# A change to a kernel

A Trainium2 kernel in raw Bass. Each change is traced through the code before it is run; then its result is given, and at the end why.

## The inputs

From the reference program:

~~~python
D_MODEL = 1024
BATCH = 1
SEQ = 256
DEPTH = 2
M_HEADS = 4
M_HEAD_DIM = 256
M_WIDTH = M_HEADS * M_HEAD_DIM
M_CHUNK = 128
CONV_WIDTH = 5
ATT_SLOTS = 8
ATT_HEAD_DIM = 64
ATT_PATTERNS = ((128, 1), (512, 4), (2048, 16))
N_PATTERNS = 3
ATT_HEADS = ATT_SLOTS * N_PATTERNS
ATT_WIDTH = ATT_HEADS * ATT_HEAD_DIM
ATT_OUT = ATT_SLOTS * ATT_HEAD_DIM
D_FF = -(-8 * D_MODEL // (3 * 256)) * 256
DN_ALPHA = (2 * DEPTH) ** 0.25
DN_BETA = (8 * DEPTH) ** -0.25
LN_EPS = 1e-5
NEG = -1e30
IN_SECTIONS = (2 * M_WIDTH, M_WIDTH, M_WIDTH, 4 * M_HEADS, 3 * ATT_WIDTH, 2 * D_MODEL)
N_IN = sum(IN_SECTIONS)
CTX_LEN = 256
GRID_W = 64
N_MIXERS = 4
MLP_HIDDEN = 4 * D_MODEL
N_MOD = 6
NORM_EPS = 1e-6
NEG_INF = -1e30
ATTN_HEADS = 16
ATTN_KV_HEADS = 4
ATTN_GROUP = ATTN_HEADS // ATTN_KV_HEADS
HEAD_DIM = D_MODEL // ATTN_HEADS
WINDOW = 128
ATTN_BLOCK = 128
ROPE_BASE = 10000.0
ROPE_AXIS_DIM = HEAD_DIM // 2
ROPE_FREQS = ROPE_AXIS_DIM // 2
GLA_HEADS = 4
GLA_VAL_DIM = D_MODEL
def setup_inputs(seed=0):
    out = dict(first_inputs(seed))
    for name, value in second_inputs(seed + 1).items():
        if name != "x":
            out[name + "_2"] = value
    return out
def setup_inputs(seed=0):
    import zlib
    import numpy as np
    out = dict(_drawn_inputs(seed))
    spreads = {}
    factors = {'conv_w': 5.326,
     'conv_b': 58.199,
     'gn_w': 8.0,
     'b_ada': 5.21,
     'g_pre_mix_2': 4.575,
     'g_post_mix_2': 6.206,
     'g_pre_mlp_2': 6.005,
     'g_post_mlp_2': 6.824,
     'attn_sink_2': 8.0,
     'gla_gate_bias_2': 3.632,
     'gla_g_norm_2': 40.021}
    for name, (base, spread) in spreads.items():
        noise = np.random.default_rng([zlib.crc32(name.encode()), seed]).standard_normal(out[name].shape)
        drawn = base * np.exp(spread * noise) if base else spread * noise
        out[name] = jnp.asarray(drawn.astype(out[name].dtype))
    for name, factor in factors.items():
        out[name] = (out[name] * factor).astype(out[name].dtype)
    return out
~~~

## The kernel

This version passes the check below. Parts that the changes do not touch are left out, as marked.

~~~python
import concourse.bass as bass
import concourse.mybir as mybir
import numpy as np
from contextlib import ExitStack
F32 = mybir.dt.float32
ALU = mybir.AluOpType
ACT = mybir.ActivationFunctionType
AX = mybir.AxisListType
P = 128
D = 1024
KD = D // P
T = 256
NT = T // P
DEPTH = 2
PW = 512
# ... lines 16 to 28 left out
COL_V = 2 * M_WIDTH
COL_O = COL_V + M_WIDTH
COL_GATE = COL_O + M_WIDTH
COL_A = COL_GATE + 4 * M_HEADS
# ... lines 33 to 39 stand in the diff
ADA_SLOTS = 2
ADA_LATER = [8 + i for i in range(16)]
ADA_EARLY = (4, 8)
START_ORDER = [0, 4, 1, 5, 2, 6, 3, 7]
WIDE = KH * PW
HEADS_PER_ADA = 4
ADA_TAIL = list(range(20, 24))
ADA_NEXT = list(range(8))
# ... lines 48 to 59 left out
    for half in range(2):
# ... lines 61 to 65 left out
G_HEADS, G_DK, G_DV, G_CHUNK, G_TAU = 4, 128, 256, 64, 16.0
MLP = 4 * D
MT = MLP // P
# ... lines 69 to 75 left out
def half_panels():
    return [(l, w, k0 + h, min(KH, k - h), c0, cols) for l, w, k0, k, c0, cols in PANELS for h in range(0, k, KH)]
def second_constants():
# ... lines 79 to 91 left out
    attn = [rot, np.cos(ang), np.sin(ang), band]
    k, q = i[:, None], i[None, :]
    same = (k // G_CHUNK) == (q // G_CHUNK)
    gla = [same & (k <= q), (k // G_CHUNK) < (q // G_CHUNK), same & (k >= q), (k // G_CHUNK) > (q // G_CHUNK)]
# ... lines 96 to 102 left out
def first_constants():
# ... lines 104 to 114 left out
    for tt in range(NT):
        rows = tc[tt * P:tt * P + P]
        for g, (win, dil) in enumerate(PATTERNS):
# ... lines 118 to 125 left out
def memory(sizes):
    at, out = 0, {}
    for name, n in sizes:
        out[name] = at
        at += n
# ... lines 131 to 137 stand in the diff
                   ("STAT", 32), ("GATE", 288), ("UT", KD * T), ("QK", 16 * T), ("SIG", KD * T), ("AQ", 12 * T),
                   ("AK", 12 * T), ("VM", NT * M_WIDTH), ("VA", NT * A_WIDTH), ("WORK", 12 * T)])
M2, ARENA2 = memory([("X", 4 * D), ("SM2", 384), ("UT2", KD * 2 * T), ("GT2", 32 * 2 * T + 320)])
M2 = {k: v + M["H"] for k, v in M2.items()}
ARENA = max(ARENA, ARENA2 + M["H"])
STAGES = [*(f"layer {l}" for l in range(DEPTH)), "attn", "gla"]
def minis(n):
    return [(h, s) for h in range(M_HEADS) for s, lag in ((3, 5), (2, 4), (1, 3), (0, 1)) if n == 2 * h + lag]
class Progress:
    phase = ""
    def __init__(self, engine, marks):
        self.engine, self.marks, self.count, self.phase_now = engine, marks, 0, ""
    def step(self, name=None):
        self.count += 1
        if name is not None:
            self.marks[Progress.phase, self.engine, name] = self.count
        return 1
    def drained(self, key):
        if key is None:
            return self.step()
        self.marks[Progress.phase, "drainer", key] = self.engine
        return self.step(key + " drained")
    def at(self, name):
        return self.marks.get((Progress.phase, self.engine, name), 1)
    def start(self, phase):
        self.over()
        Progress.phase, self.count, self.phase_now = phase, 0, phase
# ... lines 165 to 169 left out
def program(nc, a, out, marks):
    with ExitStack() as ctx:
        def sem(name):
            return ctx.enter_context(nc.semaphore(name))
        arena = ctx.enter_context(nc.sbuf_tensor("arena", [P, ARENA], F32))
        banks = [ctx.enter_context(nc.psum_tensor(f"bank{i}", [P, 512], F32)) for i in range(8)]
        pe_of, act_of, dve_of = ({s: sem(f"{e}_done {s}") for s in STAGES} for e in ("pe", "act", "dve"))
        rows1_in, rows2_in = sem("rows1_in"), sem("rows2_in")
        panel_in = [sem(f"panel{i}_in") for i in range(RING)]
        panels_free = sem("panels_free")
        ada_in = [sem(f"ada{i}_in") for i in range(ADA_SLOTS)]
        start_in = [sem(f"start{q}_in") for q in ADA_NEXT]
# ... lines 182 to 187 left out
        PE, AC, DV = (Progress(n, marks) for n in ("pe", "act", "dve"))
        def area(start, *shape):
            n = int(np.prod(shape))
            v = arena[:, start:start + n]
            if len(shape) == 1:
                return v
            names = "abcd"[:len(shape)]
            return v.rearrange(f"p ({' '.join(names)}) -> p {' '.join(names)}", **dict(zip(names, shape)))
        ring = area(M["RING"], RING, KH, PW)
# ... lines 197 to 208 left out
        H = area(M["H"], NT, D)
# ... lines 210 to 259 left out
        dg_next = area(M["CST"] + 6 * P + 2 * T, 4, P)
# ... lines 261 to 266 left out
        X = area(M2["X"], 4, D)
        sm = M2["SM2"]
        sink8 = area(sm, HEADS)
        ssq = area(sm + 16, 2, 4)
# ... lines 271 to 278 left out
        UT2 = area(M2["UT2"], KD, 2 * T)
        G0 = M2["GT2"]
# ... lines 281 to 308 left out
        def aux(at):
            return area(at, D), area(at + D, 4, P), area(at + D + 4 * P, 2, PW), area(at + 2 * D + 4 * P, D)
        def flat2(x):
            return x.rearrange("p a b -> p (a b)")
        def start_panel(q):
            n = START_ORDER.index(q)
            if n == 0:
                return area(M["CROW"] + CK, 2, CK)
            return area(M["QK"] + (n - 1) * 2 * CK if n < 6 else M["VA"] + (n - 6) * 2 * CK, 2, CK)
        def slot(n, k, cols):
            if cols == WIDE:
                return ring[:, n % RING, :, :].rearrange("p a b -> p (a b)").unsqueeze(1)
            return ring[:, n % RING, :k, :cols]
        def half_source(job, q):
            return a["w_ada"][job, q * HP:q * HP + HP, :].rearrange("(c p) k -> p c k", p=P)
        def settled(engine, stage):
# ... lines 325 to 332 stand in the diff
        @block.tensor
        def _(pe):
            st = {"next": 0, "tenant": {}, "held": set(), "panel": 0, "free": 0}
            def open_tile(key):
                b = st["next"]
                while b in st["held"]:
                    b = (b + 1) % 8
                st["next"] = (b + 1) % 8
                if b in st["tenant"]:
                    drained(*st["tenant"][b])
                st["tenant"][b] = key, Progress.phase
                marks[Progress.phase, "bank", key] = b
                return banks[b]
            def mm(out, lhsT, rhs, start=True, stop=True, done=None, t=False):
                if t:
                    ins = nc.tensor.transpose(out, lhsT, rhs)
                else:
                    ins = nc.tensor.matmul(out, lhsT, rhs, start=start, stop=stop)
                if done:
                    ins.then_inc(pe_done, PE.step(done + " full"))
                elif st["free"]:
                    ins.then_inc(panels_free, st["free"])
                    st["free"] = 0
            def panel(k=KD):
                w = []
                for h in range(0, k, KH):
                    n = st["panel"]
                    st["panel"] += 1
                    pe.wait_ge(panel_in[n % RING], 16 * (n // RING + 1))
                    w += [ring[:, n % RING, i, :] for i in range(min(KH, k - h))]
                return w
            def wide():
                n = st["panel"]
                st["panel"] += 1
                pe.wait_ge(panel_in[n % RING], 16 * (n // RING + 1))
                return ring[:, n % RING, :, :].rearrange("p a b -> p (a b)")
            def release(w):
                st["free"] += -(-len(w) // KH)
            def drained(key, stage=None):
                stage = stage or Progress.phase
                who = marks.get((stage, "drainer", key))
                if who == "act":
                    pe.wait_ge(act_of[stage], AC.of(stage, key + " drained"))
                if who == "dve":
                    pe.wait_ge(dve_of[stage], DV.of(stage, key + " drained"))
# ... lines 378 to 437 left out
            for l in range(DEPTH):
                PE.start(f"layer {l}")
                stage = f"layer {l}"
# ... lines 441 to 447 left out
                tiles = []
# ... lines 449 to 475 left out
                for p in range(4):
                    w = panel()
                    for n in range(2):
                        feature_tiles(f"QK {2 * p + n}", w, n, UT)
                        if p == 0 and n == 1:
# ... lines 481 to 483 left out
                            jobs = [[(upper, 0)], [(ones, 0), (upper, 1)], [(lower, 0), (ones, 1)], [(lower, 1)]]
# ... lines 485 to 507 left out
                def scores(u):
# ... lines 509 to 511 left out
                    for tt in range(NT):
                        keys = [f"SC {2 * u + e} {tt}" for e in range(2)]
                        tiles = [open_tile(k) for k in keys]
# ... lines 515 to 529 left out
                def values(u):
# ... lines 531 to 538 left out
                    steps = [(0, 0, 0, T), (0, 1, 0, T)] + [(g, tt, tt * P, P) for g in (1, 2) for tt in range(NT)]
# ... lines 540 to 601 left out
                for p in range(6):
                    w1, w3 = panel(), None
                    for n in range(2 if p < 5 else 1):
                        feature_tiles(f"W1 {j}", w1, n, UT)
                        w3 = w3 or panel()
# ... lines 607 to 610 left out
                for p in range(2):
                    keys = [f"W2 {p} {tt}" for tt in range(NT)]
                    tiles = [open_tile(k) for k in keys]
# ... lines 614 to 624 left out
                    if p == 0 and l == DEPTH - 1:
                        for j in range(4):
                            key = f"C {j}"
                            ps = open_tile(key)
                            pe.wait_ge(dve_done, DV.at("dg C"))
# ... lines 630 to 633 left out
            def normed_transposes(tag, dg, tiles_):
                per = 4 // tiles_
                for j in range(KD // per):
                    key = f"{tag} {j}"
                    ps = open_tile(key)
                    for e in range(per):
                        for tt in range(tiles_):
                            pe.wait_ge(dve_done, DV.at(f"dg {tag} {tt}"))
# ... lines 642 to 650 left out
            def mlp(tag, tiles_, extra):
                wide = tiles_ * P
                j = 0
                per = 4 // tiles_
                for p in range(MLP // PW):
                    w = panel()
                    for n in range(4 // per):
                        key = f"{tag} in {j}"
                        ps = open_tile(key)
                        for e in range(per):
                            for i in range(KD):
                                c = (n * per + e) * P
                                mm(ps[:, e * wide:e * wide + wide], w[i][:, c:c + P], UT2[:, i, :wide], start=(i == 0),
                                   stop=(i == KD - 1), done=key if e == per - 1 and i == KD - 1 else None)
                        extra(j)
                        j += 1
                    release(w)
                hid = GT2 if tiles_ == 4 else GT2n
                for p in range(2):
                    keys = [f"{tag} out {p} {tt}" for tt in range(tiles_)]
                    tiles = [open_tile(k) for k in keys]
                    for kg in range(MT // KD):
                        w = panel()
                        if p == 0 and kg == 0:
                            pe.wait_ge(act_done, AC.at(f"{tag} hidden"))
                        for tt in range(tiles_):
                            for i in range(KD):
                                k = KD * kg + i
# ... lines 679 to 684 stand in the diff
            def keys_values(key, w, t0):
                ps = open_tile("K" + key)
                for j in range(2):
                    for k in range(KD):
                        mm(ps[:, j * T:j * T + T], w[k][:, j * P:j * P + P], UT2[:, k, t0:t0 + T], start=(k == 0),
# ... lines 690 to 692 left out
                for e in range(2):
                    for k in range(KD):
                        mm(ps[:, e * T:e * T + T], UT2[:, k, t0 + e * P:t0 + e * P + P], w[k][:, T:2 * T], start=(k == 0),
                           stop=(k == KD - 1), done="V" + key if e and k == KD - 1 else None)
                yield
            w_kv = panel()
            pe.wait_ge(act_of[last], AC.of(last, "C 3 drained"))
            context = keys_values("C", w_kv, T)
            next(context)
            for tt in range(NT):
                pe.wait_ge(dve_done, DV.at(f"dg X {tt}"))
# ... lines 704 to 740 left out
            def scores(t):
                pe.wait_ge(dve_done, DV.at(f"rope {t}"))
                for tt in range(2):
                    keys = [f"SL {t} {e} {tt}" for e in range(2)]
                    tiles = [open_tile(k) for k in keys]
# ... lines 746 to 749 left out
                tiles = [open_tile(k) for k in keys]
# ... lines 751 to 819 left out
            w_o[1] = panel()
# ... lines 821 to 823 left out
            release(w_o[0])
            mixed(1, 0, range(7, 8), w_o[1])
            for tt in range(1, 4):
                mixed(1, tt, range(8), w_o[1])
            release(w_o[1])
            st["held"].clear()
# ... lines 830 to 840 stand in the diff
            normed_transposes("X", dg_next, 4)
            for j in range(8):
                drained(f"X {j}")
            def gz_(h):
# ... lines 845 to 850 left out
            for p in range(2):
                w = panel()
                for n in range(2):
                    feature_tiles(f"GG {2 * p + n}", w, n, UT2[:, :, :T])
# ... lines 855 to 951 left out
        def _(act):
            def func(out, x, f, **kw):
                return nc.scalar.activation(out, x, f, **kw)
# ... lines 955 to 1009 left out
            for l in range(DEPTH):
                AC.start(f"layer {l}")
                stage = f"layer {l}"
# ... lines 1013 to 1108 left out
                act.dma_start(rows[:, :, :].rearrange("p a b -> p (a b)"),
                              a["ln_mid"][l].partition_broadcast(P)).then_inc(rows2_in, 16)
# ... lines 1111 to 1135 left out
                if l == DEPTH - 1:
                    act.dma_start(area(M["CST"] + 2 * P, NC2), a["consts_attn"]).then_inc(par2_in, 16)
# ... lines 1138 to 1143 left out
                gate_row("g2", 1)
                if l == DEPTH - 1:
                    act.wait_ge(dve_done, DV.at("W3 10 drained"))
                    act.wait_ge(params_in, 16 + 32 * DEPTH)
# ... lines 1148 to 1152 left out
                    for tt in range(NT):
                        root_of("ln2", tt)
                else:
# ... lines 1156 to 1162 stand in the diff
                func(norm_places(at)[3][:, :PW], ps[:, :PW], ACT.Square, accum_out=ssq[:, half, tt:tt + 1]).then_inc(
                    act_done, AC.step())
            def x_root(tag, at, tt):
                act.wait_ge(act_done, AC.count)
                func(norm_places(at)[3], X[:, tt, :], ACT.Square, accum_out=xsq[:, tt:tt + 1]).then_inc(
                    act_done, AC.step())
# ... lines 1169 to 1175 stand in the diff
                func(aux1[:, :tiles_], ssq[:, 0, :tiles_], ACT.Identity, scale=1.0 / D, bias=RMS_EPS).then_inc(act_done, AC.step())
                for tt in range(tiles_):
                    squares(tag, at, tt, 1)
                    act.wait_ge(act_done, AC.count)
                    func(roots[:, 0, tt:tt + 1], ssq[:, 1, tt:tt + 1], ACT.Sqrt, scale=1.0 / D, bias=aux1[:, tt:tt + 1]).then_inc(
                        act_done, AC.step(f"{tag} root {tt}"))
                    if after:
                        act.wait_ge(dve_done, DV.at(f"{tag} x {tt}"))
                        x_root(after, at, tt)
            def modulated2(tag, j, tiles_, sec):
                act.wait_ge(pe_done, PE.at(f"{tag} {j} full"))
                ps = tile(f"{tag} {j}")
                if tiles_ == 4:
# ... lines 1189 to 1192 left out
                else:
                    for e in range(2):
                        ft = 2 * j + e
                        func(UT2[:, ft, :T], ps[:, e * T:e * T + T], ACT.Identity, scale=colX[:, 0, ft:ft + 1],
                            bias=adac[:, sec, ft:ft + 1]).then_inc(
                            act_done, AC.drained(f"{tag} {j}" if e else None))
            def mlp(tag, tiles_, extra):
                hid = GT2 if tiles_ == 4 else GT2n
                per = 4 // tiles_
                for j in range(MT // per):
                    act.wait_ge(pe_done, PE.at(f"{tag} in {j} full"))
                    ps = tile(f"{tag} in {j}")
                    x = hid[:, per * j:per * j + per, :].rearrange("p a b -> p (a b)")
                    func(x, ps[:, :], ACT.Relu).then_inc(act_done, AC.drained(f"{tag} in {j}"))
# ... lines 1207 to 1212 stand in the diff
            for tt in range(NT):
                act.wait_ge(dve_of[last], DV.of(last, f"x {tt}"))
                act.wait_ge(act_done, AC.count)
                func(csq, H[:, tt, :], ACT.Square, accum_out=xsq[:, tt:tt + 1]).then_inc(act_done, AC.step())
# ... lines 1217 to 1219 left out
            for tt, h in ((0, 0), (0, 1), (1, 0)):
                act.wait_ge(pe_done, PE.at(f"X {tt} {h} full"))
                ps = tile(f"X {tt} {h}")
                for e in range(4):
                    ft = 4 * h + e
                    func(UT2[:, ft, tt * P:tt * P + P], ps[:, e * P:e * P + P], ACT.Identity, scale=colX[:, 0, ft:ft + 1],
                        bias=adac[:, 0, ft:ft + 1]).then_inc(act_done, AC.drained(f"X {tt} {h}" if e == 3 else None))
            def keys_values(key, t0):
                act.wait_ge(pe_done, PE.at(f"K{key} full"))
                func(KT[:, :, t0:t0 + T], tile("K" + key).rearrange("p (a b) -> p a b", a=2), ACT.Copy).then_inc(
# ... lines 1230 to 1233 left out
            for tt in range(2):
                func(X[:, 2 + tt, :], ctx_early[:, tt, :], ACT.Copy).then_inc(act_done, AC.step())
# ... lines 1236 to 1241 left out
            def latent_exps(t, e):
# ... lines 1243 to 1245 left out
                for tt in range(2):
                    func(lat[:, tt, :], lat[:, tt, :], ACT.Exp, scale=HD ** -0.5, bias=st_[:, 1, tt:tt + 1],
                        accum_out=st_[:, 2, tt:tt + 1]).then_inc(act_done, AC.step())
                n = 8 * (t // 4) + 4 * e + t % 4
                func(st_[:, 3, :], st_[:, 1, :], ACT.Exp, bias=sinks[:, n:n + 1]).then_inc(act_done, AC.step(f"hexp {t} {e}"))
            def context_exps(t, e):
# ... lines 1252 to 1256 left out
                for tt in range(2):
                    func(con[:, tt, :], ps[:, tt * T:tt * T + T], ACT.Exp, scale=HD ** -0.5,
                        bias=st_[:, 1, 2 + tt:3 + tt], accum_out=st_[:, 2, 2 + tt:3 + tt]).then_inc(
# ... lines 1260 to 1285 left out
            turned_probs(7, 1)
            values(7)
            act.dma_start(norm_places("attn")[0], a["post"][0].partition_broadcast(P)).then_inc(rows1_in, 16)
            norm_roots("mix", "attn", 4, "Y")
# ... lines 1290 to 1302 stand in the diff
            act.dma_start(area(M["CST"] + 2 * P, 4 * P + 2 * T), a["consts_gla"]).then_inc(par2_in, 16)
            act.wait_ge(dve_done, DV.at("colX X"))
            for j in range(0, 8, 2):
                modulated2("X", j, 4, 0)
# ... lines 1307 to 1330 left out
            for j in range(4):
                act.wait_ge(pe_done, PE.at(f"GG {j} full"))
                drain(f"GG {j}", flat(gOT[:, 2 * j:2 * j + 2, :]), ACT.Silu).then_inc(act_done, AC.drained(f"GG {j}"))
                if j == 0:
                    act.wait_ge(pe_done, PE.at("DN full"))
                    ps = tile("DN")
                    func(gDT[:64, :], ps[:64, :], ACT.Copy).then_inc(act_done, AC.drained("DN"))
# ... lines 1338 to 1346 left out
            def gq(h):
                act.wait_ge(pe_done, PE.at(f"GQ {h} full"))
                ps = tile(f"GQ {h}")
                func(gQT[:, h, :], ps[:, :T], ACT.Copy, scale=G_DK ** -0.5).then_inc(act_done, AC.drained(f"GQ {h}"))
# ... lines 1351 to 1390 left out
        def _(dve):
            V = nc.vector
            st = {"ada": 0}
            def tt_(out, x, y, op):
                return V.tensor_tensor(out, x, y, op)
# ... lines 1396 to 1399 left out
            def ada(q, n, conds, cols=(0, 1)):
# ... lines 1401 to 1406 left out
            def products(w, q, conds, cols=(0, 1)):
                for c in cols:
                    for i, (tag, at) in enumerate(conds):
                        last = i == len(conds) - 1
# ... lines 1411 to 1415 left out
                        stt(w[:, c, :] if last else junk, w[:, c, :], 1.0, crow[:, at, :], ALU.mult, ALU.mult,
                            accum_out=dst).then_inc(dve_done, DV.step(f"{tag} {q}"))
# ... lines 1418 to 1489 left out
            def dve_mini(h, s):
                if s == 0:
                    dve.wait_ge(pe_done, PE.at(f"A {h} full"))
                    ps = tile(f"A {h}")
                    row = ps[:, :].rearrange("p (d s) -> p d s", d=2).unsqueeze(2).to_broadcast([P, 2, NT, T])
# ... lines 1495 to 1590 left out
            def gate(key):
                marks[Progress.phase, "dve", key] = DV.count
            dve.sem_inc(ada_free, ADA_SLOTS)
            def ada_turn(q, conds, cols=(0, 1)):
                n = st["ada"]
                st["ada"] += cols[-1] == 1
                ada(q, n, conds, cols)
            for l in range(DEPTH):
                DV.start(f"layer {l}")
                stage = f"layer {l}"
# ... lines 1601 to 1714 left out
                for p in range(2):
# ... lines 1716 to 1722 left out
                    for n in range(2):
# ... lines 1724 to 1728 left out
                        tt_(sg[:, 2 * n + 1, :], ps[:, :], sg[:, 2 * n + 1, :], ALU.mult).then_inc(
                            dve_done, DV.drained(f"WB {j}"))
                        dve.wait_ge(dve_done, DV.count)
                        tt_(x, x, sg[:, 2 * n + 1, :], ALU.add).then_inc(dve_done, DV.step(f"mix {j}"))
# ... lines 1733 to 1740 left out
                dve.wait_ge(rows2_in, 16 * (l + 1))
                affine("U")
                for j in range(FFT // 2):
# ... lines 1744 to 1746 left out
                    tt_(GT[:, 2 * j:2 * j + 2, :].rearrange("p a b -> p (a b)"), ps[:, :], sg[:, j % 4, :], ALU.mult).then_inc(
# ... lines 1748 to 1765 left out
                dve.wait_ge(act_done, AC.at("g2 1 drained"))
# ... lines 1767 to 1771 left out
                if l < DEPTH - 1:
                    normalise("ln2")
            def modulated2(tag, j, tiles_, sec):
                dve.wait_ge(pe_done, PE.at(f"{tag} {j} full"))
                ps = tile(f"{tag} {j}")
                if tiles_ == 4:
                    for x, sh in ((0, adac), (1, adacx)):
                        ts(UT2[:, j, x * T:x * T + T], ps[:, x * T:x * T + T], colX[:, x, j:j + 1], sh[:, sec, j:j + 1],
                            ALU.mult, ALU.add).then_inc(
                            dve_done, DV.drained(f"{tag} {j}" if x else None))
                else:
                    for e in range(2):
                        ft = 2 * j + e
# ... lines 1785 to 1791 stand in the diff
                for x in rows_used:
                    tt_(grow[:, x, :], grow[:, x, :], gp, ALU.mult).then_inc(dve_done, DV.step())
                for tt in range(tiles_):
                    dve.wait_ge(act_done, AC.at(f"{tag} root {tt}"))
                    dve.wait_ge(dve_done, DV.count)
                    stt(mean_sq[:, 0:1], ssq[:, 1, tt:tt + 1], 1.0 / D, aux1[:, tt:tt + 1], ALU.mult, ALU.add).then_inc(
                        dve_done, DV.step())
                    dve.wait_ge(dve_done, DV.count)
# ... lines 1800 to 1807 stand in the diff
                            dve_done, DV.drained(key))
                    dve.wait_ge(dve_done, DV.count)
                    x = X[:, tt, :]
# ... lines 1811 to 1816 stand in the diff
            for tt in range(NT):
                diagonal("X", dgc[:, 2 + tt:3 + tt, :], xsq[:, tt:tt + 1], roots[:, 1, tt:tt + 1], rst[:, 1, tt:tt + 1], tt)
            dve.wait_ge(pe_done, PE.at("X 1 1 full"))
            ps = tile("X 1 1")
            for e in range(4):
                ft = 4 + e
                ts(UT2[:, ft, P:2 * P], ps[:, e * P:e * P + P], colX[:, 0, ft:ft + 1], adac[:, 0, ft:ft + 1], ALU.mult,
                   ALU.add).then_inc(dve_done, DV.drained("X 1 1" if e == 3 else None))
            def rope(key, x, n):
# ... lines 1826 to 1828 left out
                tt_(turned[:, :n, :], y, sinT.unsqueeze(1).to_broadcast([P, n, T]), ALU.mult).then_inc(
                    dve_done, DV.drained(key))
                tt_(x, x, cosT.unsqueeze(1).to_broadcast([P, n, T]), ALU.mult).then_inc(dve_done, DV.step())
                dve.wait_ge(dve_done, DV.count)
                tt_(x, x, turned[:, :n, :], ALU.add).then_inc(dve_done, DV.step(key.replace("R", "rope ").replace("  ", " ")))
            def masked(t, e):
# ... lines 1835 to 1839 left out
                for tt in range(2):
                    dve.wait_ge(pe_done, PE.at(f"SL {t} {e} {tt} full"))
                    tt_(lat[:, tt, :], tile(f"SL {t} {e} {tt}")[:, :], band[:, tt, :], ALU.add).then_inc(
# ... lines 1843 to 1851 left out
            def probabilities(t, e):
# ... lines 1853 to 1856 left out
                tt_(st_[:, 4, :], st_[:, 2, :], st_[:, 3, :], ALU.add).then_inc(dve_done, DV.step())
# ... lines 1858 to 1877 left out
            for q in range(16, 20):
                ada_turn(q, [("ada", 1), ("adax", 2)])
            dve.wait_ge(act_done, AC.at("g1x 1 drained"))
            post("mix", "attn", 4, (0, 1), rows1_in, 16, "Y", norm_places("attn")[1])
            dve.wait_ge(dve_done, DV.count)
# ... lines 1883 to 1896 stand in the diff
            V.memset(gst[:, 8:9], 0.0).then_inc(dve_done, DV.step("dg X 0"))
            for tt in range(1, 4):
                marks[Progress.phase, "dve", f"dg X {tt}"] = 1
# ... lines 1900 to 1904 left out
            def decays(h):
# ... lines 1906 to 1912 left out
                stt(z, z, 0.0, lo, ALU.min, ALU.subtract).then_inc(dve_done, DV.step())
# ... lines 1914 to 1916 left out
                for d in range(2):
                    V.tensor_tensor_scan(gL[:, h % 2, d, :], keep, gZ[:, d, :], 0.0, ALU.mult, ALU.add).then_inc(
# ... lines 1919 to 1922 left out
                tt_(gL[:, h % 2, 1, :], gL[:, h % 2, 1, :], gZ[:, 1, :], ALU.subtract).then_inc(dve_done, DV.step(f"gsum {h}"))
            def arguments(h):
# ... lines 1925 to 1927 left out
                tt_(chunked(gQD[:, 1, :]), ends[1], chunked(b[:, 1, :T]), ALU.subtract).then_inc(dve_done, DV.step())
                tt_(chunked(gKE[:, 0, :T]), chunked(b[:, 0, :T]), ends[0], ALU.subtract).then_inc(dve_done, DV.step())
                ts(gKE[:, 0, T:], b[:, 0, T:], b[:, 0, 2 * T - 1:2 * T], None, ALU.subtract).then_inc(
                    dve_done, DV.step(f"gargs {h}"))
            def products_of(h):
# ... lines 1933 to 1935 left out
                for e in range(2):
                    tt_(gQD[:, e, :], gQD[:, e, :], gQT[:, h, :], ALU.mult).then_inc(dve_done, DV.step())
                    tt_(gKI[:, e, :], gKI[:, e, :], gKT[:, h, :T], ALU.mult).then_inc(dve_done, DV.step())
                    tt_(gKE[:, e, :], gKE[:, e, :], gKT[:, h, :], ALU.mult).then_inc(dve_done, DV.step())
                dve.wait_ge(dve_done, DV.count)
                for e in range(2):
# ... lines 1942 to 1945 left out
                    tt_(ql[:, :, 1 - e, :], q[:, :, 1 - e, :], dec, ALU.mult).then_inc(dve_done, DV.step())
# ... lines 1947 to 2028 left out
        def _(pool):
# ... lines 2030 to 2034 left out
            jobs = [(l if q in ADA_LATER else l + 1, q) for l in range(DEPTH + 1) for q in ADA_LATER + ADA_NEXT]
# ... lines 2036 to 2038 left out
def host_layout(inputs):
    def tiles(v):
# ... lines 2041 to 2060 left out
    ada = np.zeros((2 * DEPTH, 6 * D, CK), np.float32)
# ... lines 2062 to 2090 left out
def kernel(**inputs):
# ... lines 2092 to 2094 left out
    marks = {}
# ... lines 2096 to 2102 left out
~~~

## The check

Each version is built for the chip and then run in the instruction-level simulator with its race detector on. The run must end, and the outputs must be finite and agree with the reference within bounds. A version can fail by a data race, a semaphore race, a deadlock, NaN or inf, wrong values, a read of memory that it has not written, or a refusal by the build. The simulator fills memory that was never written with NaN and refuses most reads of bytes that still belong to an earlier tile.

## Change 1, to the kernel above

~~~diff
--- before.py
+++ after.py
@@ -33,7 +33,8 @@
 COL_GB = COL_A + 3 * A_WIDTH
 RES = 2
 SLOPES = np.exp2(-8.0 * np.arange(1, NPAT * SLOTS + 1, dtype=np.float32) / (NPAT * SLOTS)).astype(np.float32).reshape(NPAT, SLOTS)
-RING = 7
+RING = 6
+ORDER = (1, 2, 4, 5, 7, 6, 3)
 KH = KD // 2
 HP = 256
 CK = D + 4
@@ -131,7 +132,7 @@
     return out, at
 NCST = 4 * P + 2 * NT * T + NT * PW
 NPAR = 16 * TAPS + 16 + KD + 16 + KD * 16 + 4 * KD
-M, ARENA = memory([("RING", RING * KH * PW), ("ADAW", ADA_SLOTS * 2 * CK), ("JUNK", CK), ("CROW", 3 * CK),
+M, ARENA = memory([("RING", RING * KH * PW), ("COMB", 2048), ("ADAW", ADA_SLOTS * 2 * CK), ("JUNK", CK), ("CROW", 3 * CK),
                    ("SMALL", SMALL2), ("CST", max(NCST, 2 * P + NC2 + NP2)),
                    ("ADAC", 6 * KD), ("ADACX", 6 * KD), ("COLS", 3 * KD), ("GROW", 2 * D),
                    ("H", NT * D), ("PAR", NPAR),
@@ -325,8 +326,16 @@
             engine.wait_ge(pe_of[stage], PE.of(stage, "end"))
             engine.wait_ge(act_of[stage], AC.of(stage, "end"))
             engine.wait_ge(dve_of[stage], DV.of(stage, "end"))
+        def combos(stage, nh):
+            return [area(x, KH, nh) for x in (M["CST"] + 2 * P, M["COMB"], M["COMB"] + KH * nh)]
+        wsum = area(M["CROW"], KH, 2 * P)
+        first_of = {(l, w): min(n for n, j in enumerate(half_panels()) if j[:2] == (l, w))
+                    for l in range(2) for w in ("w_mlp_in", "w_mlp_out")}
+        def quarters(n):
+            a, b = ring[:, n % RING], ring[:, (n + 1) % RING]
+            return a[:, :, :2 * P], b[:, :, :2 * P], a[:, :, 2 * P:], b[:, :, 2 * P:]
         def norm_places(tag):
-            return aux({"attn": G0 + 12288, "gla": G0, "attn mlp": M2["UT2"], "gla mlp": M2["UT2"]}[tag])
+            return aux({"attn": G0 + 12288, "gla": G0, "attn mlp": G0, "gla mlp": M2["UT2"]}[tag])
         def tile(key):
             return banks[marks.get((Progress.phase, "bank", key), 0)]
         block = ctx.enter_context(nc.Block())
@@ -679,6 +688,55 @@
                                 mm(tiles[tt][:, :PW], hid[:, k, tt * P:tt * P + P], w[i], start=(k == 0),
                                    stop=(k == MT - 1), done=keys[tt] if k == MT - 1 else None)
                         release(w)
+            def operands(q, x, T1, T2, T4):
+                b11, b12, b21, b22 = x
+                return {1: (q[0], b11), 2: (q[1], b21), 4: (q[3], T4), 5: (wsum, T1), 7: (q[2], b12), 6: (q[0], T2), 3: (q[1], b22)}
+            def wait_for(i, name, t_name):
+                if i in (4, 5, 6, 7):
+                    pe.wait_ge(dve_done, DV.at(t_name))
+                if i in (5, 7, 6, 3):
+                    pe.wait_ge(dve_done, DV.at(f"{name} w{i}"))
+            def fast_mlp(tag, l, nh, extra):
+                tcomb = combos(tag, nh)
+                hid = area(G0, MT, 2 * nh)
+                x = [UT2[:, 4 * j:4 * j + 4, nh * n:nh * n + nh] for j in range(2) for n in range(2)]
+                for p in range(MLP // PW):
+                    w = panel()
+                    ops = operands(quarters(first_of[l, "w_mlp_in"] + 2 * p), x, *tcomb)
+                    for i in ORDER:
+                        key = f"{tag} in {p} {i}"
+                        ps = open_tile(key)
+                        wait_for(i, f"{tag} in {p}", f"{tag} x")
+                        for e in range(2):
+                            for k in range(KH):
+                                mm(ps[:, e * nh:e * nh + nh], ops[i][0][:, k, e * P:e * P + P], ops[i][1][:, k, :], start=(k == 0),
+                                   stop=(k == KH - 1), done=key if e and k == KH - 1 else None)
+                    release(w)
+                    extra(p)
+                for p in range(2):
+                    tiles = {}
+                    for kg in range(MT // KD):
+                        w = panel()
+                        x = [hid[:, KD * kg + 4 * j:KD * kg + 4 * j + 4, nh * n:nh * n + nh] for j in range(2) for n in range(2)]
+                        ops = operands(quarters(first_of[l, "w_mlp_out"] + 8 * p + 2 * kg), x, *tcomb)
+                        for i in ORDER:
+                            key = f"{tag} out {p} {i}"
+                            if kg == 0:
+                                tiles[i] = open_tile(key)
+                                st["held"].add(marks[Progress.phase, "bank", key])
+                            name = f"{tag} out {p} {kg}"
+                            if i in (1, 2) and p == 0:
+                                pe.wait_ge(act_done, AC.at(f"{tag} hidden {2 * kg + 1}"))
+                            wait_for(i, name, f"{name} x")
+                            last = kg == MT // KD - 1
+                            for u in range(nh // P):
+                                for k in range(KH):
+                                    end = u == nh // P - 1 and k == KH - 1
+                                    done = key if end and last else f"{name} {i}" if end else None
+                                    mm(tiles[i][:, u * 2 * P:(u + 1) * 2 * P], ops[i][1][:, k, u * P:u * P + P], ops[i][0][:, k, :],
+                                       start=(kg == 0 and u == 0 and k == 0), stop=(last and end), done=done)
+                        release(w)
+                    st["held"].clear()
             PE.start("attn")
             pe_done, act_done, dve_done = pe_of["attn"], act_of["attn"], dve_of["attn"]
             last = f"layer {DEPTH - 1}"
@@ -830,11 +888,11 @@
             normed_transposes("Y", norm_places("attn")[1], 4)
             for j in range(8):
                 drained(f"Y {j}")
-            def attn_extra(j):
-                if j == 16:
+            def attn_extra(p):
+                if p == 6:
                     gate_row("g2", adac[:, 5, :])
                     gate_row("g2x", adacx[:, 5, :])
-            mlp("mlp", 4, attn_extra)
+            fast_mlp("mlp", 0, T, attn_extra)
             PE.start("gla")
             pe_done, act_done, dve_done = pe_of["gla"], act_of["gla"], dve_of["gla"]
             settled(pe, "attn")
@@ -1156,7 +1214,7 @@
                     root("ln2")
             def flat(x):
                 return x.rearrange("p a b -> p (a b)")
-            def squares(tag, at, tt, half):
+            def plain_squares(tag, at, tt, half):
                 act.wait_ge(pe_done, PE.at(f"{tag} {half} {tt} full"))
                 ps = tile(f"{tag} {half} {tt}")
                 act.wait_ge(act_done, AC.count)
@@ -1169,7 +1227,18 @@
                 act.wait_ge(act_done, AC.count)
                 func(roots[:, 1, tt:tt + 1], xsq[:, tt:tt + 1], ACT.Sqrt, scale=1.0 / D, bias=RMS_EPS).then_inc(
                     act_done, AC.step(f"{tag} x root {tt}"))
-            def norm_roots(tag, at, tiles_, after):
+            def fast_squares(tag, at, tt, half, nh):
+                n = tt * P // nh
+                for i in range(2):
+                    act.wait_ge(dve_done, DV.at(f"{tag} {half} c{i + 1}{n + 1}"))
+                act.wait_ge(act_done, AC.count)
+                func(norm_places(at)[3][:, :PW], area(M2["UT2"], 4, D)[:, tt, PW * half:PW * half + PW], ACT.Square,
+                    accum_out=ssq[:, half, tt:tt + 1]).then_inc(act_done, AC.step())
+            def norm_roots(tag, at, tiles_, after, nh=0):
+                if nh:
+                    squares = lambda tag, at, tt, half: fast_squares(tag, at, tt, half, nh)
+                else:
+                    squares = plain_squares
                 for tt in range(tiles_):
                     squares(tag, at, tt, 0)
                 act.wait_ge(act_done, AC.count)
@@ -1207,6 +1276,29 @@
                     act.wait_ge(act_done, AC.count)
                     func(x, x, ACT.Square).then_inc(act_done, AC.step(f"{tag} hidden" if j == MT // per - 1 else None))
                     extra(j)
+            def fast_mlp(tag, nh, extra, post_row):
+                hid = area(G0, MT, 2 * nh)
+                for p in range(MLP // PW):
+                    act.wait_ge(pe_done, PE.at(f"{tag} in {p} 1 full"))
+                    func(hid[:, 4 * p:4 * p + 2, nh:], tile(f"{tag} in {p} 1")[:, :2 * nh].rearrange("p (a b) -> p a b", a=2),
+                        ACT.Copy).then_inc(act_done, AC.drained(f"{tag} in {p} 1"))
+                    for i, n in ((1, 1), (2, 2), (2, 1), (1, 2)):
+                        act.wait_ge(dve_done, DV.at(f"{tag} in {p} c{i}{n}"))
+                        t = 4 * p + 2 * (i - 1)
+                        x = hid[:, t:t + 2, nh * (n - 1):nh * n]
+                        func(x, x, ACT.Relu).then_inc(act_done, AC.step())
+                        act.wait_ge(act_done, AC.count)
+                        func(x, x, ACT.Square).then_inc(act_done, AC.step(f"{tag} hidden {p}" if (i, n) == (1, 2) else None))
+                    extra(p)
+                t = nh // P
+                for p in range(2):
+                    if p:
+                        act.wait_ge(pe_done, PE.at(f"{tag} out 1 1 3 full"))
+                        post_row()
+                    act.wait_ge(pe_done, PE.at(f"{tag} out {p} 1 full"))
+                    func(area(M2["UT2"], 4, D)[:, t:2 * t, PW * p:PW * p + 2 * P],
+                        tile(f"{tag} out {p} 1")[:, :2 * nh].rearrange("p (a b) -> p a b", b=2 * P), ACT.Copy).then_inc(
+                        act_done, AC.drained(f"{tag} out {p} 1"))
             AC.start("attn")
             pe_done, act_done, dve_done = pe_of["attn"], act_of["attn"], dve_of["attn"]
             last = f"layer {DEPTH - 1}"
@@ -1290,13 +1382,14 @@
             act.wait_ge(dve_done, DV.at("colX Y"))
             for j in range(0, 8, 2):
                 modulated2("Y", j, 4, 3)
-            def attn_extra(j):
-                if j == 16:
+            def attn_extra(p):
+                if p == 6:
                     gate_row("g2", 0)
                     gate_row("g2x", 1)
-            mlp("mlp", 4, attn_extra)
-            act.dma_start(norm_places("attn mlp")[0], a["post"][1].partition_broadcast(P)).then_inc(rows2_in, 16)
-            norm_roots("mlp out", "attn mlp", 4, "next")
+            def attn_post_row():
+                act.dma_start(norm_places("attn mlp")[0], a["post"][1].partition_broadcast(P)).then_inc(rows2_in, 16)
+            fast_mlp("mlp", T, attn_extra, attn_post_row)
+            norm_roots("mlp out", "attn mlp", 4, "next", T)
             AC.start("gla")
             pe_done, act_done, dve_done = pe_of["gla"], act_of["gla"], dve_of["gla"]
             settled(act, "attn")
@@ -1785,7 +1878,7 @@
                         ts(UT2[:, ft, :T], ps[:, e * T:e * T + T], colX[:, 0, ft:ft + 1], adac[:, sec, ft:ft + 1], ALU.mult,
                             ALU.add).then_inc(
                             dve_done, DV.drained(f"{tag} {j}" if e else None))
-            def post(tag, at, tiles_, rows_used, rows_sem, n, after=None, dg=None):
+            def post(tag, at, tiles_, rows_used, rows_sem, n, after=None, dg=None, fast=False):
                 gp, _, tmp, _ = norm_places(at)
                 dve.wait_ge(rows_sem, n)
                 dve.wait_ge(dve_done, DV.count)
@@ -1800,8 +1893,12 @@
                     reciprocal_root(rst[:, 0, tt:tt + 1], roots[:, 0, tt:tt + 1], mean_sq[:, 0:1], newton2[:, 0:1])
                     for half in range(2):
                         key = f"{tag} {half} {tt}"
-                        dve.wait_ge(pe_done, PE.at(key + " full"))
-                        ps = tile(key)
+                        if fast:
+                            key = f"{tag} row {half} {tt}"
+                            ps = area(M2["UT2"], 4, D)[:, tt, PW * half:PW * half + PW]
+                        else:
+                            dve.wait_ge(pe_done, PE.at(key + " full"))
+                            ps = tile(key)
                         dve.wait_ge(dve_done, DV.count)
                         stt(tmp[:, half, :], ps[:, :], rst[:, 0, tt:tt + 1],
                             grow[:, rows_used[tt // 2], PW * half:PW * half + PW], ALU.mult, ALU.mult).then_inc(
@@ -1811,6 +1908,107 @@
                     tt_(x, x, tmp.rearrange("p a b -> p (a b)"), ALU.add).then_inc(dve_done, DV.step(f"{tag} x {tt}"))
                     if after:
                         diagonal(after, dg[:, tt:tt + 1, :], xsq[:, tt:tt + 1], roots[:, 1, tt:tt + 1], rst[:, 1, tt:tt + 1], tt)
+            def panel_sums(name, n, i, after):
+                a11, a12, a21, a22 = quarters(n)
+                if i == 5:
+                    for m in (n, n + 1):
+                        dve.wait_ge(panel_in[m % RING], 16 * (m // RING + 1))
+                    if after:
+                        dve.wait_ge(pe_done, PE.at(f"{after} full"))
+                    tt_(wsum, a21, a22, ALU.add).then_inc(dve_done, DV.step(f"{name} w5"))
+                    dve.wait_ge(dve_done, DV.count)
+                    tt_(a21, a11, a21, ALU.subtract).then_inc(dve_done, DV.step(f"{name} w7"))
+                elif i == 6:
+                    dve.wait_ge(pe_done, PE.at(f"{after} full"))
+                    tt_(a11, wsum, a11, ALU.subtract).then_inc(dve_done, DV.step(f"{name} w6"))
+                else:
+                    dve.wait_ge(pe_done, PE.at(f"{after} full"))
+                    dve.wait_ge(dve_done, DV.count)
+                    tt_(a12, a12, a11, ALU.subtract).then_inc(dve_done, DV.step(f"{name} w3"))
+            def token_sums(name, x, tcomb, again):
+                (b11, b12, b21, b22), (T1, T2, T4) = x, tcomb
+                dve.wait_ge(dve_done, DV.count)
+                if again:
+                    tt_(T2, b12, b11, ALU.add).then_inc(dve_done, DV.step())
+                    dve.wait_ge(dve_done, DV.count)
+                    tt_(T1, b22, T2, ALU.subtract).then_inc(dve_done, DV.step())
+                else:
+                    tt_(T1, b12, b11, ALU.subtract).then_inc(dve_done, DV.step())
+                    dve.wait_ge(dve_done, DV.count)
+                    tt_(T2, b22, T1, ALU.subtract).then_inc(dve_done, DV.step())
+                    tt_(b12, b22, b12, ALU.subtract).then_inc(dve_done, DV.step())
+                dve.wait_ge(dve_done, DV.count)
+                tt_(T4, T2, b21, ALU.subtract).then_inc(dve_done, DV.step(f"{name} x"))
+            def first_sum(name, c, read):
+                dve.wait_ge(act_done, AC.at(f"{name} 1 drained"))
+                dve.wait_ge(pe_done, PE.at(f"{name} 2 full"))
+                tt_(c[1, 1], c[1, 2], read(2), ALU.add).then_inc(dve_done, DV.drained(f"{name} 2"))
+                marks[Progress.phase, "dve", f"{name} c11"] = DV.count
+            def product_sums(name, c, read):
+                def sum_of(to, x, i, op, done=None):
+                    dve.wait_ge(dve_done, DV.count)
+                    tt_(to, x, read(i), op).then_inc(dve_done, DV.drained(f"{name} {i}") if done is None else DV.step())
+                    if done:
+                        marks[Progress.phase, "dve", f"{name} {done}"] = DV.count
+                dve.wait_ge(pe_done, PE.at(f"{name} 6 full"))
+                dve.wait_ge(dve_done, DV.count)
+                tt_(c[1, 2], c[1, 2], read(6), ALU.add).then_inc(dve_done, DV.drained(f"{name} 6"))
+                dve.wait_ge(dve_done, DV.count)
+                tt_(c[2, 1], c[1, 2], read(7), ALU.add).then_inc(dve_done, DV.drained(f"{name} 7"))
+                tt_(c[1, 2], c[1, 2], read(5), ALU.add).then_inc(dve_done, DV.step())
+                dve.wait_ge(dve_done, DV.count)
+                tt_(c[2, 2], c[2, 1], read(5), ALU.add).then_inc(dve_done, DV.drained(f"{name} 5"))
+                marks[Progress.phase, "dve", f"{name} c22"] = DV.count
+                dve.wait_ge(dve_done, DV.count)
+                tt_(c[2, 1], c[2, 1], read(4), ALU.subtract).then_inc(dve_done, DV.drained(f"{name} 4"))
+                marks[Progress.phase, "dve", f"{name} c21"] = DV.count
+                dve.wait_ge(pe_done, PE.at(f"{name} 3 full"))
+                tt_(c[1, 2], c[1, 2], read(3), ALU.add).then_inc(dve_done, DV.drained(f"{name} 3"))
+                marks[Progress.phase, "dve", f"{name} c12"] = DV.count
+            def fast_mlp(tag, l, nh, between):
+                tcomb = combos(tag, nh)
+                hid = area(G0, MT, 2 * nh)
+                x = [UT2[:, 4 * j:4 * j + 4, nh * n:nh * n + nh] for j in range(2) for n in range(2)]
+                jobs = [(f"{tag} in {p}", first_of[l, "w_mlp_in"] + 2 * p) for p in range(MLP // PW)]
+                dve.wait_ge(act_done, AC.at("Y 6 drained" if nh == T else "Y 2 drained"))
+                token_sums(f"{tag}", x, tcomb, False)
+                panel_sums(*jobs[0], 5, None)
+                for p, (name, n) in enumerate(jobs):
+                    c = {(i, m): hid[:, 4 * p + 2 * i - 2:4 * p + 2 * i, nh * (m - 1):nh * m] for i in (1, 2) for m in (1, 2)}
+                    read = lambda i: tile(f"{name} {i}")[:, :2 * nh].rearrange("p (a b) -> p a b", a=2)
+                    panel_sums(name, n, 6, f"{name} 1")
+                    panel_sums(name, n, 3, f"{name} 2")
+                    first_sum(name, c, read)
+                    between(p)
+                    if p + 1 < len(jobs):
+                        panel_sums(*jobs[p + 1], 5, f"{name} 5")
+                    product_sums(name, c, read)
+                out_ = area(M2["UT2"], 4, D)
+                steps = [(p, kg) for p in range(2) for kg in range(MT // KD)]
+                done = lambda p, kg, i: f"{tag} out {p} {i}" if kg == MT // KD - 1 else f"{tag} out {p} {kg} {i}"
+                for at, (p, kg) in enumerate(steps):
+                    name = f"{tag} out {p} {kg}"
+                    n = first_of[l, "w_mlp_out"] + 2 * at
+                    x = [hid[:, KD * kg + 4 * j:KD * kg + 4 * j + 4, nh * m:nh * m + nh] for j in range(2) for m in range(2)]
+                    before = done(*steps[at - 1], 6) if at else f"{jobs[-1][0]} 6"
+                    last = before[:-1] + "5"
+                    panel_sums(name, n, 5, last)
+                    if p == 0:
+                        dve.wait_ge(act_done, AC.at(f"{tag} hidden {2 * kg + 1}"))
+                    dve.wait_ge(pe_done, PE.at(f"{before} full"))
+                    token_sums(name, x, tcomb, p == 1)
+                    if at and kg == 0:
+                        product_sums(f"{tag} out {p - 1}", c, read)
+                    panel_sums(name, n, 6, done(p, kg, 1))
+                    panel_sums(name, n, 3, done(p, kg, 2))
+                    between(8 + at)
+                    if kg == MT // KD - 1:
+                        t = nh // P
+                        c = {(i, m): out_[:, t * (m - 1):t * m, PW * p + 2 * P * (i - 1):PW * p + 2 * P * i] for i in (1, 2) for m in (1, 2)}
+                        key = f"{tag} out {p}"
+                        read = lambda i, key=key: tile(f"{key} {i}")[:, :2 * nh].rearrange("p (a b) -> p a b", b=2 * P)
+                        first_sum(key, c, read)
+                product_sums(f"{tag} out 1", c, read)
             DV.start("attn")
             pe_done, act_done, dve_done = pe_of["attn"], act_of["attn"], dve_of["attn"]
             ts(sink8, sinks, HD ** 0.5, None, ALU.mult).then_inc(dve_done, DV.step())
@@ -1883,14 +2081,17 @@
             gain_columns("Y", 1, 3, True)
             for j in range(1, 8, 2):
                 modulated2("Y", j, 4, 3)
-            for q in ADA_TAIL:
-                ada_turn(q, [("ada", 1), ("adax", 2)])
-            gate("g2")
-            gate("g2x")
-            for q in ADA_NEXT:
-                ada_turn(q, [("next", 1), ("nextx", 2)])
+            def turn(at):
+                if at < 4:
+                    ada_turn(ADA_TAIL[at], [("ada", 1), ("adax", 2)])
+                    if at == 3:
+                        gate("g2")
+                        gate("g2x")
+                elif at < 12:
+                    ada_turn(ADA_NEXT[at - 4], [("next", 1), ("nextx", 2)])
+            fast_mlp("mlp", 0, T, turn)
             dve.wait_ge(act_done, AC.at("g2x 1 drained"))
-            post("mlp out", "attn mlp", 4, (0, 1), rows2_in, 16 * (DEPTH + 1), "next", dg_next)
+            post("mlp out", "attn mlp", 4, (0, 1), rows2_in, 16 * (DEPTH + 1), "next", dg_next, True)
             DV.start("gla")
             pe_done, act_done, dve_done = pe_of["gla"], act_of["gla"], dve_of["gla"]
             settled(dve, "attn")
~~~

### Trace

1. Hunks in order.
 - RING goes 7 to 6; ORDER is new.
 - A 2048-float COMB is placed after RING.
 - Helpers: `combos` (CST+2P and COMB), `wsum` (CROW row 0), `first_of`, `quarters`; "attn mlp" scratch moves from UT2 to G0.
 - PE: `operands`, `wait_for` and `fast_mlp` with seven products, holding seven banks in the out half; `attn_extra` moves to p == 6.
 - ACT: `fast_squares`, `norm_roots(nh)`, `fast_mlp`, and the post row DMA moved inside it.
 - DVE: `post(fast)`, `panel_sums`, `token_sums`, `first_sum`, `product_sums`, `fast_mlp`, and `turn`, which spreads the ada work.

2. Layout. The old ring took 7*4*512 = 14336 floats; the new one takes 12288, plus COMB 2048 = 14336. Every later offset is unchanged. T1 takes CST+256 to CST+1280 (4*256 floats); `dg_next` starts at 6P+2T = 1280, so they touch without overlap. T2 and T4 fill COMB exactly. `wsum` is 1024 floats in a row of CK = 1028, while the ada turns use rows 1 and 2. `out_` is 4*1024 = 4096, the size of UT2. All fit.

3. Algebra. q0..q3 are W(k0,c0), W(k1,c0), W(k0,c1), W(k1,c1), named a11, a12, a21, a22. S1 = a21+a22, w7 = a11-a21, w6 = S1-a11, w3 = a12-w6. T1 = b12-b11, T2 = b22-T1, b12 becomes b22-b12, T4 = T2-b21. Sums: c11 = P1+P2; U2 = P1+P6; c21 = U2+P7-P4; c22 = U2+P7+P5; c12 = U2+P5+P3. These are Winograd's identities. For p == 1 b12 already holds b22-b12: T2 = that + b11 and T1 = b22-T2 recover the same values. Correct.

4. Does DVE overwrite a weight quarter before PE reads it? w7 writes a21, which only product 7 reads, after w7. w6 writes a11 behind `{name} 1 full`; w3 writes a12 behind `{name} 2 full`. Product 4 reads a22, which is never written. The next `wsum` write waits for product 5 full, and w6, its other reader, is covered by the `dve.wait_ge(dve_done, DV.count)` before w3. RAW pairs have `dve.wait_ge(dve_done, DV.count)`; w6 relies on the wait before w7, which covers w5. Closed.

5. Can a refill land under DVE? `release(w)` posts on PE's next matmul without `done`, mostly product 1 of the following panel. Product 3 came earlier in PE order and had waited for w3, the last DVE access to the panel. DVE's `panel_in` wait precedes w5, without which PE cannot release, so no later fill can satisfy it. Closed.

6. Slots, with index 7p + position modulo 8. For p=1, product 2 needs P1(0) drained (ACT), product 4 needs P2(0) (`first_sum`), product 5 needs P4(0). The last comes from `product_sums(0)`, behind `panel_sums(1, 5)`, which asks only for `in 0 5 full` and the loaded panel. No cycle. At p=6 the gate tiles need at most P4(6)-like tenants, drained by `product_sums(6)` after P3(6); the `gate` marks were set in `between(3)`. The last trip, p=7, drains before the out loop.

7. Out half, p=0: seven banks are opened over in-7 tenants, all drained by `product_sums(in 7)`. p=1 starts in the eighth bank (tenant P3(in 7)); product 2 takes P1(0)'s, drained by ACT; product 4 takes P2(0)'s, drained at step 3; product 5 takes P4(0)'s, drained at step 4. That step waits for `out 0 6 full` and `out 0 3 full`, both already issued by PE, before w6 asks for `out 1 0 1 full`. No cycle.

8. Accumulation. `start=(kg == 0 and u == 0 and k == 0)` once per bank: for u=1 the first matmul finds the bits clear and overwrites, and later kg trips add. The Trainium skill's PSUM page states that `first_mm` clears the whole bank over the quadrants written, so a second start at u=1 would have been the hazard; none is given. The columns under u=0 get no stop; the same page says `last_mm` has no effect. Closed on values.

9. Token sums. In kg=0, DVE waits for `hidden 1`, covering hid rows 0-7; in kg=3 for `hidden 7`. `before` is product 6, the last reader of T1, T2, T4 in ORDER. PE waits for `x` on 4, 5, 7, 6; product 1 reads b11 and product 2 b21, not written by the sums. Marks: `mlp out 0 1` (product 1) against `mlp out 0 1 3` (kg 1) stay distinct; `before[:-1] + "5"` gives `mlp in 7 5`, then `mlp out 0 0 5`, then `mlp out 0 5`, all stepped by PE.

10. Product sums on one engine: c12 is rewritten with P5 straight after c21 reads it, a same-queue WAR. c22 waits for c21. The final c12 sum follows waits that cover the P5 update. Waiting for product 6 covers 4, 5, 7, since matmuls complete in program order by the TensorE page. Each sum has one PSUM input, which is legal, and ACT's relus wait for c11, c22, c21, c12 marks set after the last write of each.

11. Scratch at G0: does the row DMA overwrite live hid? It goes out after `mlp out 1 1 3 full`, so rows 0-15 are finished; the row covers rows 0-1. The squares' junk at G0+2560 is rows 5-6, after `out 1 1 full`. `tmp` is written after `out 1 3 full`. UT2 as `out_` is written only after all in-products. T1 over rot/cos/sin comes after attention, with Y transposes between. hid p=6 at G0+12288 reuses "attn" scratch whose readers precede Y.

12. Ada turns: p 0-3 take 20-23, p 4-7 and steps 0-3 take 0-7, in the pool's order; twelve in all. Square inputs: tt 0,1 wait for c11, c21; tt 2,3 for c12, c22. Half 1 and its columns match.

13. Could RING = 6 starve a holder? Visible code holds two panels (four halves) with `w1`/`w3` or `w_o`. The lines holding others are omitted, as is PANELS with its order for `first_of`; nothing printed shows seven halves held.

14. Forecast: no fault follows from the printed lines. The riskiest new access is DVE's in-place writes into ring slots; it closes on `dve.wait_ge(pe_done, PE.at(f"{after} full"))` and PE's wait for w3 before release. Leftover risk is omitted ring holding and rounding of the fp32 sums. A pass is expected.

Verdict before the run: it passes the check (chance of passing: 77 in 100).

### Result

The version passed the check. It also gave the right result on a Trainium2 chip.

## Why change 1 passed

A near version failed with a data race:

~~~text
RaceCondition: Single-core race (core 0)
READ(arena) without proper synchronization with prior op WRITE(arena) which is Activation instruction #509, but this READ is only synchronized with Activation instructions through #507.
Prior Instruction I-7849 : ACT Activation out=[dt.float32@arena_set+32466:[[53010, 128], [1, 256]]] in=[dt.float32@bank7_set+256:[[512, 128], [1, 256]], dt.float32@arena_set+25634:[[53010, 128], [1, 1]], dt.float32@arena_set+31866:[[53010, 128], [1, 1]], 0] func=ActivationFunctionType.Identity  update:S[act_done attn]++1
[cut]
~~~

From that version to this one:

~~~diff
--- before.py
+++ after.py
@@ -1895,4 +1895,5 @@
                         key = f"{tag} {half} {tt}"
                         if fast:
+                            key = f"{tag} row {half} {tt}"
                             ps = area(M2["UT2"], 4, D)[:, tt, PW * half:PW * half + PW]
                         else:
@@ -1970,4 +1971,5 @@
                 x = [UT2[:, 4 * j:4 * j + 4, nh * n:nh * n + nh] for j in range(2) for n in range(2)]
                 jobs = [(f"{tag} in {p}", first_of[l, "w_mlp_in"] + 2 * p) for p in range(MLP // PW)]
+                dve.wait_ge(act_done, AC.at("Y 6 drained" if nh == T else "Y 2 drained"))
                 token_sums(f"{tag}", x, tcomb, False)
                 panel_sums(*jobs[0], 5, None)
~~~

The easiest break is the first DVE read of `UT2`. Four of its eight feature tiles are written by ACT (`for j in range(0, 8, 2): modulated2("Y", j, 4, 3)`) and four by DVE. `token_sums` now reads them on DVE, which needs a wait on ACT as well as `dve.wait_ge(dve_done, DV.count)`. The line that supplies it is `dve.wait_ge(act_done, AC.at("Y 6 drained" if nh == T else "Y 2 drained"))`. It waits for ACT's last Y tile, so it covers 0, 2 and 4 too.

The near version lacks it. Its message names an ACT Identity from `bank7` columns 256 to 511 with scale and bias columns, Activation #509, while the reader is ordered only through #507. That is the second half of Y 0: with the arena's row of 53010 floats set by `ARENA2 + M["H"]`, `UT2` starts at 32210, and the output at 32466 is feature tile 0, columns 256 to 511. The cut message does not name the reader; likely it is `tt_(T1, b12, b11, ALU.subtract)`, the first DVE read, since b12 holds tiles 0 to 3 in columns 256 to 511.

The rule comes from the message and from the first Trainium skill page: engines are unsynchronized and need semaphores. The fresh key `f"{tag} row {half} {tt}"` also differs. It keeps `post` from re-marking product keys such as `mlp out 1 1`; its absence alone was not run.

The trace in hindsight. The forecast was right, but the deciding wait was never traced: step 9 starts at kg=0 and skips the first `token_sums`, and no step quotes the Y 6 wait or asks why `row` is in the key. Steps 3, 4, 8 and 10 close real risks.

Step 6, "drained by `product_sums(6)` after P3(6)": product 4 is drained before the `3 full` wait, after only `6 full`. Step 7, "seven banks are opened over in-7 tenants": six are, since the step itself leaves P3 of in 7 in the eighth; the first goes over an older tile. Nor does `product_sums` drain all of them: ACT drains `in 7 1` and `first_sum` drains `in 7 2`.

Step 11 says that the readers of the "attn" scratch precede Y. The Y transposes themselves read its diagonals, through `normed_transposes("Y", norm_places("attn")[1], 4)`; they still come before the hid writes.

Step 6's gate tiles and step 13's ring holding rest on omitted lines; the pass settles ring holding and the rounding doubt for the checker, and the chip run gave right values.

To carry over. When an engine newly reads a buffer that two engines fill in alternate tiles, check that it waits for the other engine's last tile as well as its own count.
